# A change to a kernel

A Trainium2 kernel in raw Bass. Each change is traced through the code before it is run; then its result is given, and at the end why.

## The inputs

From the reference program:

~~~python
D_MODEL = 1024
BATCH = 1
SEQ = 256
DEPTH = 4
CHUNK = 64
N_MIXERS = 3
HEAD_DIM = 64
N_HEADS = D_MODEL // HEAD_DIM
D_FF = -(-8 * D_MODEL // (3 * 256)) * 256
RMS_EPS = 1e-6
ROPE_THETA = 10000.0
RW_DECAY_LORA = max(32, int(round(1.8 * D_MODEL ** 0.5 / 32)) * 32)
RW_AAA_LORA = max(32, int(round(1.8 * D_MODEL ** 0.5 / 32)) * 32)
RW_MV_LORA = max(32, int(round(1.3 * D_MODEL ** 0.5 / 32)) * 32)
RW_GATE_LORA = max(32, int(round(0.6 * D_MODEL ** 0.8 / 32)) * 32)
RW_GN_EPS = HEAD_DIM * 1e-5
SB_QBLOCK = 128
DS_TOPK_MAX = 256
DS_IDX_HEADS = 8
DS_IDX_DIM = 64
DS_QBLOCK = CHUNK
DS_IN_WIDTH = 3 * D_MODEL + DS_IDX_HEADS * DS_IDX_DIM + DS_IDX_DIM + DS_IDX_HEADS
N_RWKV = (DEPTH + 2) // 3
N_SB = (DEPTH + 1) // 3
N_DSA = DEPTH // 3
DEPTH_2 = 2
H_NA = 4
H_DIL = 6
H_GQ = 6
H_GKV = 2
NA_W = H_NA * HEAD_DIM
DIL_W = H_DIL * HEAD_DIM
GQ_W = H_GQ * HEAD_DIM
GKV_W = H_GKV * HEAD_DIM
D_MIX = NA_W + DIL_W + GQ_W
GRID_W = 64
NA_KH_MAX = 8
NA_KW = 16
def setup_inputs(seed=0):
    out = dict(first_inputs(seed))
    for name, value in second_inputs(seed + 1).items():
        if name != "x":
            out[name + "_2"] = value
    return out
def setup_inputs(seed=0):
    import zlib
    import numpy as np
    out = dict(_drawn_inputs(seed))
    spreads = {}
    factors = {'norm_ffn': 2.986,
     'rw_w1': 8.0,
     'rw_w2': 8.0,
     'rw_v0': 45.346,
     'rw_v1': 17.867,
     'rw_k_k': 4.075,
     'rw_ln_w': 5.504,
     'ds_q_norm': 8.0,
     'ds_k_norm': 8.0,
     'q_norm_g_2': 4.538,
     'k_norm_g_2': 4.429,
     'out_norm_g_2': 2.856,
     'norm2_g_2': 3.694,
     'conv_b_2': 5.477,
     'rw_v2': 6.867,
     'rpb_2': 3.196}
    for name, (base, spread) in spreads.items():
        noise = np.random.default_rng([zlib.crc32(name.encode()), seed]).standard_normal(out[name].shape)
        drawn = base * np.exp(spread * noise) if base else spread * noise
        out[name] = jnp.asarray(drawn.astype(out[name].dtype))
    for name, factor in factors.items():
        out[name] = (out[name] * factor).astype(out[name].dtype)
    return out
~~~

## The kernel

This version passes the check below. Parts that the changes do not touch are left out, as marked.

~~~python
import numpy as np
import concourse.bass as bass
from concourse import mybir
from contextlib import ExitStack, contextmanager
D, S, P = 1024, 256, 128
KT = D // P
NT = S // P
NH, HD = 16, 64
F_FF = 2816
FT = F_FF // P
CH = 64
N_SEL, IDX_HEADS = 64, 8
# ... lines 13 to 24 left out
for _n, _w in [("ones", P), ("eps", 1), ("gn_eps", 1), ("ident", P), ("tri", P), ("head_ones", P), ("head_mean", P),
               ("rot0", P), ("rot1", P), ("rot2", P), ("cos0", S), ("sin0", S), ("cos1", S), ("sin1", S),
               ("cos2", S), ("sin2", S), ("stick_neg", 3 * P), ("visible", 3 * P), ("dilated", 2 * S),
               ("scan_keep", S), ("rw_mask", 2 * CH), ("head_sum", 32), ("head_back", P), ("eye", CH),
               ("level0t", CH)] \
        + [(f"level{i}", CH) for i in range(6)]:
# ... lines 31 to 48 left out
class Steps:
# ... lines 50 to 57 left out
    def repeat(self, count, per, first=0):
        with self.eng.Fori(first, first + count) as i:
            before, self.off = self.n, i * per - first * per
            yield i
            assert self.n - before == per, (self.n - before, per)
        self.n, self.off = before + count * per, 0
# ... lines 64 to 82 left out
    tiles = us = ropes = 0
# ... lines 84 to 106 left out
def build_program(nc, layers, x_in, wa, wd, tab_in, vec_in, na_in, out):
# ... lines 108 to 113 left out
    with ctx:
        def sb(name, shape):
            return ctx.enter_context(nc.sbuf_tensor(name, shape, f32))
# ... lines 117 to 119 left out
        qkv = sb("qkv", [P, 32, S])
        vtok = sb("vtok", [P, NT, D])
        oT = sb("oT", [P, KT, S])
# ... lines 123 to 130 left out
        dec = sb("dec", [P, KT * S // CH, CH + 1])
# ... lines 132 to 155 left out
        B = [ctx.enter_context(nc.psum_tensor(f"bank{i}", [P, 512], f32)) for i in range(8)]
        sems = {}
        for n in ("const_loaded tab_loaded x_loaded x_added sq_ready ssum_ready std_ready h_ready a_used d_used "
                  "silu_ready "
                  "act_ready conv_ready dve_step act_step proj_evac vtok_done vtok_ready stored "
                  "z_done zm_ready ln_ready sp_ready suffix_done lg_ready p_ready pv_done ot_evac "
                  "e_done cos_ready k_padded s_done sm_ready nmx_ready e_ready pn_ready t_done pt_ready "
                  "nr_in nr_mm nr_std qk_ready idx_mm idx_relu idx_added na_loaded "
# ... lines 164 to 170 stand in the diff
                  "w_hi w_lo dn_hi dn_lo h_raw h_hi act_raw act_hi xm_raw xm_hi  o_hi o_ready "
                  "gu_ready down_done squared squares_summed first_summed out_done wi_mm wi_ready").split():
            sems[n] = ctx.enter_context(nc.semaphore(n))
# ... lines 174 to 176 left out
        block = ctx.enter_context(nc.Block())
# ... lines 178 to 183 left out
        CHN = S // CH
# ... lines 185 to 189 left out
        scb, sck = [part(c, 0, 2 * CH) for c in range(CHN)], [part(c, 1024, 2 * CH) for c in range(CHN)]
        Xc, XTc, Qc = [[part(c, a, CH) for c in range(CHN)] for a in (2048, 2560, 3072)]
        def by_chunk(t):
            return t.rearrange("p (c n d) -> p c n d", c=CHN, n=KT)
        bb_tok = by_chunk(hT[:, :, :].rearrange("p a b -> p (a b)"))
        v_tok = by_chunk(planes[:, 7, :])
        kb_tok = by_chunk(ring_d[:, :, :].rearrange("p a b -> p (a b)"))
# ... lines 197 to 202 left out
        rhs_, u_, state_, gn_t = rows64(0), rows64(2), rows64(4), rows64(6)
        factors = small[:, 0:32].rearrange("p (n c) -> p n c", n=KT)
        def tok(c):
            return slice(c * CH, (c + 1) * CH)
        def eight(t):
            return t.rearrange("p (n d) -> p n d", n=KT)
# ... lines 209 to 215 stand in the diff
        def y_part(i):
            if i < 3:
                return eight(chain_bank(i, "y")[:, :]), slice(0, KT), tok(i)
            n = slice(4 * (i - 3), 4 * (i - 3) + 4)
            return eight(B[2 if i == 3 else 0][:, :])[:, n, :], n, tok(3)
        def y_of(c, h, n):
            return eight(chain_bank(c, "y")[:, :])[h, n, :] if c < 3 else eight(B[2 if n < 4 else 0][:, :])[h, n, :]
        def half_rows(t, h):
            return t[:, 4 * h:4 * h + 4, :].rearrange("p a b -> p (a b)").rearrange("p (m t) -> p m t", t=CH)
        RW_OUT_BANKS = (4, 3, 5, 6)
        def rwkv_pe(pe, L, product):
# ... lines 227 to 232 left out
            def one(n, j, group, used=1):
# ... lines 234 to 237 left out
                else:
                    for p in range(4):
                        pe.wait_ge(s["xm_ready"], 24 * r + p + 1)
                        for k in (2 * p, 2 * p + 1):
                            ks, o = slice(k * P, (k + 1) * P), B[4][:, 0:S]
# ... lines 243 to 251 left out
            def spread(n):
                q, a = 32 * (n % 4), TAB["head_back"][0]
                cols = slice(n // 4 * S, (n // 4 + 1) * S)
# ... lines 255 to 270 left out
            def decay_rate(n):
                c, cols, b = slice(n * P, (n + 1) * P), slice(n % 2 * S, (n % 2 + 1) * S), 2 * (n // 2 % 2)
# ... lines 273 to 275 left out
                three(B[b][:, cols], w2a2, slice(0, 64), c, work_r[:, 7, :], work_r[:, 4, :])
                last = three(B[b + 1][:, cols], w2a2, slice(64, 128), c, work_r[:, 7, :], work_r[:, 4, :])
                if n in (1, 3, 5):
                    last.then_inc(s["lora2_mm"], 2)
                elif n == 7:
# ... lines 281 to 307 left out
            def gate_of(n):
                p, c = n % 2, slice(n * P, (n + 1) * P)
                if n >= 2:
                    pe.wait_ge(s["gate_ready"], 8 * r + n - 1)
                three(B[p][:, 0:S], g2a, slice(0, P), c, work_r[:, 4, :], work_r[:, 5, :], stop=False)
                last = three(B[p][:, 0:S], g2v2, slice(0, 32), c, work_r[:, 7, :], work_r[:, 6, :], start=False)
                if L["idx"]:
                    last = three(B[2 + p][:, 0:S], g2v2, slice(32, 64), c, work_r[:, 7, :], work_r[:, 6, :])
                if n < 7:
                    last.then_inc(s["gate_mm"], 1)
                else:
                    last.then_inc(s["a_used"], 2)
            for n in range(KT):
# ... lines 321 to 376 stand in the diff
                for n, h in each_head():
                    last = mm(b[h, n, :], scb[c][h, n, CH:2 * CH], ident_of(h), start=True, stop=True)
                last.then_inc(s[f"lx_mm{t}"], 1)
            def turned_zero(c):
                q, t = counts(c)
                pe.wait_ge(s["q_ready1"], 6 * q + 1)
                if c > 2:
# ... lines 384 to 390 stand in the diff
                for t in range(2):
                    if lv == 1:
                        pe.wait_ge(s[f"q_ready{t}"], 6 * q + 1)
                    else:
                        pe.wait_ge(s[f"xn_ready{t}"], 4 * q + lv - 1)
# ... lines 396 to 402 stand in the diff
                q = counts(a)[0]
                for t in range(2):
                    pe.wait_ge(s[f"q_ready{t}"], 6 * q + lv + 1)
                if lv == 1:
                    pe.wait_ge(s["xt_ready"], q + 1)
# ... lines 408 to 410 left out
                b0, b1 = [eight(level_bank(a + t, 1)[:, :]) for t in range(2)]
                for n, h in each_head():
                    o = other(h)
                    even = mm(b0[h, n, :], XTc[a][h, n, :], Qc[a][h, n, :], start=True, stop=True)
                    odd = mm(b1[h, n, :], XTc[a + 1][o, n, :], Qc[a + 1][o, n, :], start=True, stop=True)
                even.then_inc(s["xn_mm0"], 1)
                odd.then_inc(s["xn_mm1"], 1)
            def level_turned(a, lv):
# ... lines 419 to 421 left out
                b0, b1 = [eight(level_bank(a + t, 2)[:, :]) for t in range(2)]
                for n, h in each_head():
                    even = mm(b0[h, n, :], Xc[a][h, n, :], ident_of(h), start=True, stop=True)
                    odd = mm(b1[other(h), n, :], Xc[a + 1][h, n, :], ident_of(h), start=True, stop=True)
                even.then_inc(s["xt_mm0"], 1)
                odd.then_inc(s["xt_mm1"], 1)
            def last_turned(c):
                q, t = counts(c)
                pe.wait_ge(s[f"q_ready{t}"], 6 * q + 6)
                pe.wait_ge(s[f"xtn_ready{t}"], (5 + t) * q + 4 + t)
                b = eight(level_bank(c, 2)[:, :])
# ... lines 433 to 476 stand in the diff
                last.then_inc(s["y_mm"], 1)
            def state(c):
                b = eight(chain_bank(c, "s")[:, :])
                if c < 2:
# ... lines 481 to 494 stand in the diff
                b, n, t = y_part(i)
                pe.wait_ge(s["y_ready"], 5 * r + i + 1)
                mm(b, T("head_mean"), oT[:, n, t], start=True, stop=True).then_inc(s["gn_mu"], 1)
# ... lines 498 to 501 left out
            def out_unit(k):
# ... lines 503 to 505 left out
                for m in range(KT):
                    o, ms = B[RW_OUT_BANKS[m // 2]][:, (m % 2) * S:(m % 2 + 1) * S], slice(m * P, (m + 1) * P)
                    mm(o, w[:, 0, ms], x[:, 0, k, :], start=(k == 0 and m % 2 == 0), stop=False, skip_group_check=True)
                    mm(o, w[:, 0, ms], x[:, 1, k, :], start=False, stop=False, skip_group_check=True)
                    last = mm(o, w[:, 1, ms], x[:, 0, k, :], start=False, stop=(k == KT - 1), skip_group_check=True)
# ... lines 511 to 513 left out
            def bonus_sum(i):
                pe.wait_ge(s["rk_ready"], 8 * r + 2 * i + 2)
                if i >= 2:
# ... lines 517 to 528 stand in the diff
            bonus_sum(1)
            level_product(0, 1)
            turned_zero(1)
            bonus_sum(2)
# ... lines 533 to 542 stand in the diff
            level_zero(2)
            level_zero(3)
            solve(0)
            level_product(2, 1)
            outputs_known(0)
            turned_zero(3)
            state(0)
# ... lines 550 to 557 stand in the diff
            solve(1)
            level_product(2, 3)
            level_turned(2, 2)
# ... lines 561 to 566 left out
            right(2)
# ... lines 568 to 571 left out
            head_square(1)
            last_turned(2)
            last_turned(3)
# ... lines 575 to 582 stand in the diff
            head_square(2)
            outputs(3)
            head_mean(3)
# ... lines 586 to 590 left out
        def rwkv_act(act, L, A, hi, root_table, inverse_root, step):
# ... lines 592 to 604 left out
            def evac(n, k, row):
                act.wait_ge(s["a_used"], u + n + 1)
                return A(qkv[:, row, :], B[4 + k % 4][:, 0:S], ACT.Copy).then_inc(s["proj_evac"], 1)
# ... lines 608 to 629 left out
            def rates(n):
                b, cols = 2 * (n // 2 % 2), slice(n % 2 * S, (n % 2 + 1) * S)
# ... lines 632 to 636 left out
                A(qkv[:, n, :], B[b + 1][:, cols], ACT.Sigmoid, bias=V(f"a0_{j}", n)).then_inc(s["lora2_ready"], 1)
            def falling(h):
                act.wait_ge(s["cum_done"], 8 * r + 4 * h + 4)
                A(dec[:, 16 * h:16 * h + 16, 1:CH + 1], half_rows(cum, h), ACT.Exp, scale=-KAPPA)
# ... lines 641 to 698 left out
            def key_factor(n):
                A(qkv[:, n, :], qkv[:, n, :], ACT.Identity, bias=small[:, 56 + n:57 + n], scale=V(f"k_a_{j}", n))\
# ... lines 701 to 713 left out
            def tokens(i):
                c, k = i % CHN, i // CHN
                act.wait_ge(s["tok_mm"], 12 * r + i + 1)
                if i == 8:
                    act.wait_ge(s["rq_done"], r + 1)
                A((v_tok, kb_tok, bb_tok)[k][:, c, :, :], eight(B[i % 4][:, :]), ACT.Copy)\
                    .then_inc(s["tok_ready"], 1)
            def copy_x(c, lv):
                q, t = 2 * r + c // 2, c % 2
                act.wait_ge(s[f"xn_mm{t}"], 4 * q + lv)
                A(Xc[c], eight(level_bank(c, 1)[:, :]), ACT.Copy).then_inc(s[f"xn_ready{t}"], 1)
            def copy_turned(c, lv):
                q, t = 2 * r + c // 2, c % 2
                act.wait_ge(s[f"xt_mm{t}"], (5 + t) * q + lv + t)
                A(XTc[c], eight(level_bank(c, 2)[:, :]), ACT.Copy).then_inc(s[f"xtn_ready{t}"], 1)
            def copy_rhs(c):
                act.wait_ge(s["rhs_mm"], 4 * r + c + 1)
                A(rhs_, eight(chain_bank(c, "r")[:, :]), ACT.Copy).then_inc(s["rhs_ready"], 1)
            def copy_u(c):
# ... lines 733 to 736 left out
                A(u_, eight(chain_bank(c, "r")[:, :]), ACT.Copy, scale=-1.0).then_inc(s["u_ready"], 1)
            def copy_y(i):
                b, n, t = y_part(i)
                act.wait_ge(s["y_mm"], 5 * r + i + 1)
                A(oT[:, n, t], b, ACT.Copy).then_inc(s["y_ready"], 1)
            def centred_square(i):
# ... lines 743 to 746 left out
                A(gn_t[:, n, :], oT[:, n, t], ACT.Square).then_inc(s["gn_sq"], 1)
# ... lines 748 to 750 left out
                inverse_root(gn_t[:, n, :], b, T("gn_eps"), 1.0, s["gn_std"])
            def o_high(c):
                act.wait_ge(s["o_raw"], 5 * r + c + 1)
# ... lines 754 to 760 stand in the diff
            act.wait_ge(s["gate_ready"], 8 * r + 8)
            copy_turned(1, 0)
            for lv in range(1, 5):
# ... lines 764 to 769 left out
                if j == 0 and lv > 2:
                    h = slice(4 * lv - 12, 4 * lv - 8)
                    A(v_first[:, h, :].rearrange("p a b -> p (a b)"),
                      qkv[:, 4 * lv + 4:4 * lv + 8, :].rearrange("p a b -> p (a b)"), ACT.Copy)
# ... lines 774 to 822 left out
            for h in range(2):
                act.wait_ge(s["o_raw"], 5 * r + 4 + h)
                last = A(rw_o_split[:, 0, 4 * h:4 * h + 4, tok(3)], oT[:, 4 * h:4 * h + 4, tok(3)], ACT.Copy)
# ... lines 826 to 828 left out
        def rwkv_dve(dve, L, v, step, lo, add_banks):
# ... lines 830 to 858 left out
            def rows(a, h):
                return qkv[:, a + 4 * h:a + 4 * h + 4, :].rearrange("p a b -> p (a b)").rearrange("p (m t) -> p m t", t=CH)
# ... lines 861 to 866 left out
            def removal_key(n):
                dve.wait_ge(s["kk_spread"], 8 * r + 8)
                v.scalar_tensor_tensor(out=qkv[:, 24 + n, :], in0=qkv[:, 8 + n, :], scalar=V(f"k_k_{j}", n),
# ... lines 870 to 932 left out
            g = slice(0, 64 if j else 32)
# ... lines 934 to 942 left out
            def values(h):
                return qkv[:, 16 + 4 * h:20 + 4 * h, :].rearrange("p a b -> p (a b)")
# ... lines 945 to 953 left out
            for h in range(2):
# ... lines 955 to 957 left out
                ins = v.tensor_tensor(half_rows(oT, h), rows(0, h), rows(24, h), ALU.mult)
# ... lines 959 to 964 left out
            for h in range(2):
                dve.wait_ge(s["dec_ready"], 2 * r + h + 1)
                last = v.tensor_tensor(half_rows(oT, h), half_rows(oT, h), half_rows(cum, h), ALU.mult)
# ... lines 968 to 972 left out
            for h in range(2):
                step.did(v.tensor_tensor(rows(24, h), rows(24, h), dec[:, 16 * h:16 * h + 16, 0:CH], ALU.mult))
            step.did(v.tensor_scalar(small[:, 0:32].unsqueeze(2), dec[:, :, CH:CH + 1], 1.0, None, ALU.mult))
            if j:
# ... lines 977 to 979 left out
                last.then_inc(s["v_final"], 1)
# ... lines 981 to 990 left out
            for n in range(KT):
                dve.wait_ge(s["proj_evac"], L["proj"] + 17 + n)
                v.scalar_tensor_tensor(out=sq[:, n, :], in0=hT[:, n, :], scalar=V(f"r_k_{j}", n), in1=qkv[:, 8 + n, :],
                                       op0=ALU.mult, op1=ALU.mult).then_inc(s["rk_ready"], 1)
                if n in (3, 7):
                    h = n // 4
                    dve.wait_ge(s["rk_ready"], 8 * r + n + 1)
# ... lines 998 to 1000 left out
                    last = v.tensor_tensor(rows(0, h), half_rows(hT, h), dec[:, 16 * h:16 * h + 16, 1:CH + 1], ALU.mult)
                    if h:
# ... lines 1003 to 1016 stand in the diff
                        v.tensor_tensor(XTc[c], lt, wide("level0t", CH, KT), ALU.mult).then_inc(s["xt_ready"], 1)
            def factor(c, lv):
                q, t = 2 * r + c // 2, c % 2
                dve.wait_ge(s[f"lx_mm{t}"], 6 * q + lv + 1)
                v.tensor_tensor(Qc[c] if lv else Xc[c], eight(level_bank(c, 0)[:, :]), wide(f"level{lv}", CH, KT),
                                ALU.mult).then_inc(s[f"q_ready{t}"], 1)
            def carry(c):
                dve.wait_ge(s["st_mm"], 3 * r + c + 1)
                v.tensor_tensor(state_, eight(chain_bank(c, "s")[:, :]),
                                factors[:, :, c:c + 1].broadcast_to([P, KT, CH]), ALU.mult).then_inc(s["st_ready"], 1)
            def bonus(i):
                dve.wait_ge(s["rk_sum"], 4 * r + i + 1)
                q2 = sq[:, 2 * i:2 * i + 2, :].rearrange("p a b -> p (a b)")
                v.tensor_tensor(q2, B[6 + i % 2][:, :], qkv[:, 16 + 2 * i:18 + 2 * i, :].rearrange("p a b -> p (a b)"),
                                ALU.mult).then_inc(s["bonus_ready"], 1)
            def gated(n):
                dve.wait_ge(s["bonus_ready"], 4 * r + n // 2 + 1)
                step.did(v.scalar_tensor_tensor(out=sq[:, n, :], in0=sq[:, n, :], scalar=V(f"ln_b_{j}", n),
                                                in1=gate[:, n, :], op0=ALU.add, op1=ALU.mult))
            def centre(i):
                b, n, t = y_part(i)
                dve.wait_ge(s["gn_mu"], 5 * r + i + 1)
                v.tensor_tensor(oT[:, n, t], oT[:, n, t], b, ALU.subtract).then_inc(s["gn_c"], 1)
            def gained(i):
                b, n, t = y_part(i)
                dve.wait_ge(s["gn_sq"], 5 * r + i + 1)
                dve.wait_ge(s["gain_ready"], 8 * r + 8)
                step.did(v.tensor_tensor(oT[:, n, t], oT[:, n, t], extra[:, n, t], ALU.mult))
            def normed(i):
# ... lines 1046 to 1048 left out
                step.did(v.tensor_tensor(oT[:, n, t], oT[:, n, t], gn_t[:, n, :], ALU.mult))
                step.settle()
                v.tensor_tensor(oT[:, n, t], oT[:, n, t], sq[:, n, t], ALU.add).then_inc(s["o_raw"], 1)
            def o_low_of(c):
# ... lines 1053 to 1061 stand in the diff
            bonus(1)
            factor(0, 1)
            factor(1, 1)
# ... lines 1065 to 1074 stand in the diff
            factor(3, 0)
            factor(2, 1)
            factor(3, 1)
# ... lines 1078 to 1108 left out
            for h in range(2):
                dve.wait_ge(s["o_hi"], 8 * L["mixers"] + 4 * h + 4)
                o = slice(4 * h, 4 * h + 4)
                v.tensor_tensor(rw_o_split[:, 1, o, tok(3)], oT[:, o, tok(3)],
                                rw_o_split[:, 0, o, tok(3)].bitcast(f32), ALU.subtract).then_inc(s["o_ready"], 4)
# ... lines 1114 to 1132 left out
        def v_pair(t):
            return qkv[:, 16 + t, :]
        hT_flat = hT[:, :, :].rearrange("p a b -> p (a b)")
        def keys_of(kind, qt):
            if kind == "dsa":
                return slice(0, P) if qt == 0 else slice(P, 3 * P)
            return slice(qt * S, (qt + 1) * S)
# ... lines 1140 to 1165 left out
        def att_pe(pe, L, unit, norm):
            mm, kind, u = nc.tensor.matmul, L["kind"], L["u"]
            f, N, lag, H = FIRST[kind], PROJ[kind], LAG[kind], L["heads"]
            tiles = L["tiles"] + (5 if kind == "dsa" else 0)
# ... lines 1170 to 1183 left out
            def index_weights():
                pe.wait_ge(s["proj_evac"], L["proj"] + 1)
                for qt in range(NT):
                    last = nc.tensor.transpose(B[0][:, 8 * qt:8 * qt + 8], qkv[0:8, 29, qt * P:(qt + 1) * P],
                                               T("ident")[0:8, 0:8])
                last.then_inc(s["wi_mm"], 1)
            def index_rope(n):
# ... lines 1191 to 1193 left out
                mm(norm_rope_bank(L, n)[:, S:2 * S], T("rot0"), qkv[:, 28 - (5 - n) % 5, :], start=True, stop=True)\
                    .then_inc(s["nr_mm"], 1)
            def index_pair(j):
# ... lines 1197 to 1201 left out
                for qt in range(NT):
                    for e in range(2):
                        h = slice(HD * e, HD * e + HD)
                        last = mm(B[e][:, keys_of(kind, qt)], qkv[h, 24 + j, qt * P:(qt + 1) * P],
                                  qkv[h, 28, 0:(qt + 1) * P], start=True, stop=True)
                last.then_inc(s["idx_mm"], 2)
            def norm_rope(i):
                b, rope = norm_rope_bank(L, tiles - L["tiles"] + i), rope_of(kind, i // 2)
                pe.wait_ge(s["nr_in"], H + i + 1)
                if tiles + i - 1 > L["tiles"]:
# ... lines 1212 to 1216 left out
            def turn_v(t):
                pe.wait_ge(s["proj_evac"], L["proj"] + unit_at(kind, 2, t) + 1)
                for st in range(NT):
                    last = nc.tensor.transpose(turn_bank(kind, t)[:, st * P:(st + 1) * P],
                                               qkv[:, 16 + t, st * P:(st + 1) * P], T("ident"))
                last.then_inc(s["vtok_done"], 1)
            def turn_last_v():
                pe.wait_ge(s["proj_evac"], L["proj"] + N)
                for t in (6, 7):
                    for st in range(NT):
                        last = nc.tensor.transpose(turn_bank(kind, t)[:, st * P:(st + 1) * P],
                                                   qkv[:, 16 + t, st * P:(st + 1) * P], T("ident"))
                last.then_inc(s["vtok_done"], 2)
            def scores(t):
# ... lines 1231 to 1233 left out
                elif kind == "dsa":
# ... lines 1235 to 1237 left out
                for qt in range(NT):
                    for e in range(2):
                        h = slice(HD * e, HD * e + HD)
                        keys = slice(0, (qt + 1) * P if kind == "dsa" else S)
                        last = mm(B[e][:, keys_of(kind, qt)], qkv[h, t, qt * P:(qt + 1) * P], qkv[h, 8 + t, keys],
# ... lines 1243 to 1258 left out
            def pv(t):
                pe.wait_ge(s["pt_ready"], H + 2 * t + 2)
                pv_free(t)
                for st in range(NT):
                    for e in range(2):
                        h = slice(HD * e, HD * e + HD)
                        a = P if kind == "dsa" and st else 0
                        last = mm(pv_bank(L, t)[h, a:S], v_pair(t)[:, st * P + HD * e:st * P + HD * e + HD],
                                  turned(e)[:, st * S:(st + 1) * S - a], start=(st == 0), stop=(st == NT - 1),
                                  skip_group_check=True)
# ... lines 1269 to 1274 left out
            def segment_sum(seg):
# ... lines 1276 to 1279 left out
                elif seg == 1:
# ... lines 1281 to 1284 left out
            def out_unit(k):
# ... lines 1286 to 1288 left out
                for m in range(KT):
                    if k == 0 and m % 2 == 0:
                        bank_free(OUT_BANKS[kind][m // 2])
                    o, ms = B[OUT_BANKS[kind][m // 2]][:, (m % 2) * S:(m % 2 + 1) * S], slice(m * P, (m + 1) * P)
                    mm(o, w[:, 0, ms], x[:, 0, k, :], start=(k == 0 and m % 2 == 0), stop=False, skip_group_check=True)
                    mm(o, w[:, 0, ms], x[:, 1, k, :], start=False, stop=False, skip_group_check=True)
                    last = mm(o, w[:, 1, ms], x[:, 0, k, :], start=False, stop=(k == KT - 1), skip_group_check=True)
# ... lines 1296 to 1298 left out
            def bank_free(b):
# ... lines 1300 to 1308 left out
                elif b in (2, 7):
                    pe.wait_ge(s["qk_ready"], tiles + 15 + (b == 7))
            def z(t):
# ... lines 1312 to 1314 left out
                for e in range(2):
                    h = slice(HD * e, HD * e + HD)
                    mm(B[e][:, 0:S], qkv[h, 8 + t, 0:P], qkv[h, t, :], start=True, stop=True)
                for e in range(2):
                    h = slice(HD * e, HD * e + HD)
                    last = mm(B[e][:, S:S + P], qkv[h, 8 + t, P:S], qkv[h, t, P:S], start=True, stop=True)
                last.then_inc(s["z_done"], 2)
            def suffix(h):
# ... lines 1323 to 1326 left out
                mm(b[:, 0:S], T("tri"), soft_(h)[:, 0:S], start=True, stop=False, skip_group_check=True)
                mm(b[:, P:S], T("ones"), soft_(h)[:, S:384], start=False, stop=True, skip_group_check=True)
                mm(b[:, S:384], T("tri"), soft_(h)[:, S:384], start=True, stop=True,
                   skip_group_check=True).then_inc(s["suffix_done"], 1)
            def stick_pv(t):
# ... lines 1332 to 1334 left out
                for e in range(2):
                    h = slice(HD * e, HD * e + HD)
                    mm(o[h, :], v_pair(t)[:, HD * e:HD * e + HD], logit_(2 * t + e)[:, 0:S], start=True, stop=False,
                       skip_group_check=True)
                for e in range(2):
                    h = slice(HD * e, HD * e + HD)
                    last = mm(o[h, P:S], v_pair(t)[:, P + HD * e:P + HD * e + HD], logit_(2 * t + e)[:, S:384],
                              start=False, stop=True, skip_group_check=True)
                last.then_inc(s["pv_done"], 2)
            for n in range(N + OUT_SLOTS[kind][-1] + 1):
                if n < N:
                    one(n)
                elif n - N in OUT_SLOTS[kind]:
# ... lines 1348 to 1394 left out
        def att_act(act, L, A, hi, root, step, inverse_root):
            kind, H = L["kind"], L["heads"]
            f, N, lag = FIRST[kind], PROJ[kind], LAG[kind]
            tiles, gain = L["tiles"] + (5 if kind == "dsa" else 0), f"gain{GAIN_OF[kind] + L['idx']}"
            def norm_rope_in(i):
# ... lines 1400 to 1403 left out
                A(squared(i), qkv[:, row, :], ACT.Square)
                A(gained_(i), qkv[:, row, :], ACT.Copy, scale=V(gain, row)).then_inc(s["nr_in"], 1)
            def norm_rope_root(i):
                act.wait_ge(s["nr_mm"], tiles + i + 1)
                inverse_root(root_(i), norm_rope_bank(L, tiles - L["tiles"] + i)[:, 0:S], T("eps"), 1.0, s["nr_std"])
# ... lines 1409 to 1426 left out
            def out_pair(t):
                act.wait_ge(s["pv_done"], 2 * L["pairs"] + 2 * t + 2)
                if kind == "multi":
                    A(sq[:, t, :], pv_bank(L, t), ACT.Square).then_inc(s["on_sq"], 1)
                    A(qkv[:, t, :], pv_bank(L, t), ACT.Copy).then_inc(s["ot_evac"], 1)
# ... lines 1432 to 1439 left out
            def segment_high(seg):
                for n in range(*SEGMENTS[seg]):
                    act.wait_ge(s["on_ready"], 8 * L["multis"] + n + 1)
                    A(x_split[2][:, 0, n, :], qkv[:, n, :], ACT.Copy).then_inc(s["o_hi"], 1)
# ... lines 1444 to 1527 left out
        def att_dve(dve, L, v, step, lo, rms_inverse, add_banks):
            kind, H, r = L["kind"], L["heads"], L["multis"]
            f, N, lag = FIRST[kind], PROJ[kind], LAG[kind]
            tiles = L["tiles"] + (5 if kind == "dsa" else 0)
            M = 8 * L["mixers"]
            def evac(n):
# ... lines 1534 to 1536 left out
                v.tensor_tensor(qkv[:, row, :], unit_bank(n)[:, 0:S], inv_rms(), ALU.mult).then_inc(s["proj_evac"], 1)
            def index_factors():
                dve.wait_ge(s["wi_mm"], 1)
                v.tensor_scalar(small[:, 16:32], B[0][:, 0:16], IDX_HEADS ** -0.5 * HD ** -0.5, None, ALU.mult)\
# ... lines 1541 to 1554 left out
                    step.did(v.tensor_tensor(t1, norm_rope_bank(L, tiles - L["tiles"] + i)[:, S:2 * S],
                                             T("sin" + rope), ALU.mult))
# ... lines 1557 to 1868 left out
        def _(act):
# ... lines 1870 to 1881 left out
            def inverse_root(dst, src, bias, scale, sem):
# ... lines 1883 to 2099 left out
def constants():
# ... lines 2101 to 2108 left out
    same = i[:, None] // HD == i[None, :] // HD
# ... lines 2110 to 2149 left out
    count = sum(((delta % dd == 0) & (delta // dd <= (w // 2) // dd)).astype(np.int64)
# ... lines 2151 to 2153 left out
    row, col = i[:, None] % CH, np.arange(CH)[None, :]
# ... lines 2155 to 2158 left out
    for lv in range(6):
# ... lines 2160 to 2263 left out
~~~

## The check

Each version is built for the chip and then run in the instruction-level simulator with its race detector on. The run must end, and the outputs must be finite and agree with the reference within bounds. A version can fail by a data race, a semaphore race, a deadlock, NaN or inf, wrong values, a read of memory that it has not written, or a refusal by the build. The simulator fills memory that was never written with NaN and refuses most reads of bytes that still belong to an earlier tile.

## Change 1, to the kernel above

~~~diff
--- before.py
+++ after.py
@@ -164,7 +164,7 @@
                   "on_sq on_sum on_std on_ready "
                   "xx_ready xm_ready lora1_mm lora1_hi lora1_ready lora2_mm lora2_ready kk_sq kk_sum kk_std kk_inv kk_spread kk_done "
                   "cum_done dec_ready dec_edge k_done bb_done kb_done rq_done a_read ka_rest kf_ready v1_mm gate_hi gate_in gate_mm gate_ready v_scaled "
-                  "v_final rk_ready rk_sum bonus_ready gain_ready tok_mm tok_ready score_mm score_ready lt_ready xt_ready "
+                  "v_final rk_ready rk_sum bonus_ready gain_ready tok_mm tok_ready score_mm score_ready lt_ready xt_ready tok_side parts_done "
                   "lx_mm0 lx_mm1 q_ready0 q_ready1 xn_mm0 xn_mm1 xn_ready0 xn_ready1 xt_mm0 xt_mm1 xtn_ready0 xtn_ready1 "
                   "rhs_mm rhs_ready u_mm u_ready st_mm st_ready y_mm y_ready gn_mu gn_c gn_sq gn_var gn_std "
                   "o_raw rw_hi "
@@ -209,7 +209,7 @@
         def level_bank(c, j):
             return B[3 * (c % 2) + j]
         def score_bank(c, i):
-            return level_bank(c, i % 3) if c < 2 else B[6 + i % 2]
+            return level_bank(c, i % 3) if c < 2 else B[6 + c % 2]
         def chain_bank(c, what):
             return B[{"r": 6, "s": 6, "y": 7}[what]] if c < 2 else B[{"r": 6, "s": 0, "y": 7}[what]] if c == 2 \
                 else B[1]
@@ -321,56 +321,66 @@
                 gate_of(n)
             for m in range(1, 8):
                 one(22 + m, 16 + m, 5)
-            def each_head():
-                for n in range(KT):
+            def each_head(count=KT):
+                for n in range(count):
                     for e in range(2):
                         yield n, slice(HD * e, HD * e + HD)
             def other(h):
                 return slice(HD, P) if h.start == 0 else slice(0, HD)
+            def side(c, h):
+                return other(h) if c % 2 else h
             def ident_of(h):
                 return T("ident")[h, h]
+            def parted(k):
+                pe.wait_ge(s["parts_done"], 5 * r + k)
             def to_tokens(i):
-                c, j = i % CHN, i // CHN
                 if i >= 4:
-                    pe.wait_ge(s["tok_ready"], 12 * r + i - 3)
-                b = eight(B[i % 4][:, :])
+                    pe.wait_ge(s["tok_ready"], 8 * r + (i - 2 if i < 8 else i // 2 + 1))
+                if i >= 8:
+                    pe.wait_ge(s["tok_side"], 4 * r + (i - 6) // 2)
+                b0, b1 = eight(B[i % 4][:, :]), eight(B[i % 4 + 1][:, :])
                 for n, h in each_head():
-                    src = (qkv[h, 16 + n, tok(c)], qkv[h, 8 + n, tok(c)], oT[h, n, tok(c)])[j]
-                    last = mm(b[h, n, :], src, ident_of(h), start=True, stop=True)
-                last.then_inc(s["tok_mm"], 1)
+                    def block(c):
+                        return (qkv[h, 16 + n, tok(c)], qkv[h, 8 + n, tok(c)], oT[h, n, tok(c)])[i // CHN]
+                    even = mm(b0[h, n, :], block(i % CHN), ident_of(h), start=True, stop=True)
+                    odd = mm(b1[other(h), n, :], block(i % CHN + 1), ident_of(h), start=True, stop=True)
+                even.then_inc(s["tok_mm"], 1)
+                odd.then_inc(s["tok_mm"], 1)
             pe.wait_ge(s["gate_ready"], 8 * r + 8)
             if L["idx"]:
                 pe.wait_ge(s["v_final"], 1)
-            for i in range(4):
+            for i in (0, 2):
                 to_tokens(i)
             pe.wait_ge(s["kb_done"], r + 1)
-            for i in range(4, 8):
+            for i in (4, 6):
                 to_tokens(i)
             pe.wait_ge(s["bb_done"], r + 1)
-            for i in range(8, 12):
+            for i in (8, 10):
                 to_tokens(i)
             def counts(c):
                 return 2 * r + c // 2, c % 2
-            def score_part(c, i):
-                g = 4 * (c - 2) + i
-                if g in (0, 1):
-                    pe.wait_ge(s["bonus_ready"], 4 * r + 3 + g)
-                elif g > 1:
-                    pe.wait_ge(s["score_ready"], 16 * r + 7 + g)
+            def score_part(a, i):
+                if a:
+                    if i == 0:
+                        pe.wait_ge(s["bonus_ready"], 4 * r + 4)
+                    else:
+                        pe.wait_ge(s["score_ready"], 16 * r + 8 + 2 * i)
                 elif i == 3:
-                    pe.wait_ge(s["score_ready"], 16 * r + 4 * c + 1)
-                b = score_bank(c, i)[:, :].rearrange("p (n t) -> p n t", n=4)
-                for n in range(4):
-                    for h in (slice(0, HD), slice(HD, P)):
-                        m = 4 * (i % 2) + n
-                        left = qkv[h, 8 + m, tok(c)] if i >= 2 else oT[h, m, tok(c)]
-                        last = mm(b[h, n, :], left, qkv[h, m:m + 25:24, tok(c)], start=True, stop=True)
-                last.then_inc(s["score_mm"], 1)
+                    pe.wait_ge(s["score_ready"], 16 * r + 2)
+                b0, b1 = [score_bank(a + t, i)[:, :].rearrange("p (n t) -> p n t", n=4) for t in range(2)]
+                for n, h in each_head(4):
+                    m = 4 * (i % 2) + n
+                    def left(c):
+                        return qkv[h, 8 + m, tok(c)] if i >= 2 else oT[h, m, tok(c)]
+                    even = mm(b0[h, n, :], left(a), qkv[h, m:m + 25:24, tok(a)], start=True, stop=True)
+                    odd = mm(b1[other(h), n, :], left(a + 1), qkv[h, m:m + 25:24, tok(a + 1)], start=True, stop=True)
+                even.then_inc(s["score_mm"], 1)
+                odd.then_inc(s["score_mm"], 1)
             def level_zero(c):
                 q, t = counts(c)
                 pe.wait_ge(s["lt_ready"], 4 * r + c + 1)
                 if c < 2:
-                    pe.wait_ge(s["score_ready"], 16 * r + 4 * c + 4)
+                    pe.wait_ge(s["score_ready"], 16 * r + 7 + c)
                 else:
                     pe.wait_ge(s[f"q_ready{t}"], 6 * q)
                 b = eight(level_bank(c, 0)[:, :])
@@ -384,7 +394,7 @@
                     pe.wait_ge(s["xtn_ready1"], 6 * q)
                 b = eight(level_bank(c, 2)[:, :])
                 for n, h in each_head():
-                    last = mm(b[other(h), n, :], Xc[c][h, n, :], ident_of(h), start=True, stop=True)
+                    last = mm(b[h, n, :], Xc[c][other(h), n, :], ident_of(other(h)), start=True, stop=True)
                 last.then_inc(s["xt_mm1"], 1)
             def level_product(a, lv):
                 q = counts(a)[0]
@@ -396,7 +406,8 @@
                 b0, b1 = [eight(level_bank(a + t, 0)[:, :]) for t in range(2)]
                 for n, h in each_head():
                     even = mm(b0[h, n, :], scb[a][h, n, CH:2 * CH], Xc[a][h, n, :], start=True, stop=True)
-                    odd = mm(b1[other(h), n, :], scb[a + 1][h, n, CH:2 * CH], Xc[a + 1][h, n, :], start=True, stop=True)
+                    o = other(h)
+                    odd = mm(b1[o, n, :], scb[a + 1][h, n, CH:2 * CH], Xc[a + 1][h, n, :], start=True, stop=True)
                 even.then_inc(s["lx_mm0"], 1)
                 odd.then_inc(s["lx_mm1"], 1)
             def level_update(a, lv):
@@ -433,44 +444,55 @@
                 for n, h in each_head():
                     last = mm(b[h, n, :], Qc[c][h, n, :], XTc[c][h, n, :], start=True, stop=True)
                 last.then_inc(s[f"xt_mm{t}"], 1)
-            def right(c):
+            def right(c, first=True, second=True):
                 b = eight(chain_bank(c, "r")[:, :])
-                if c == 0:
-                    pe.wait_ge(s["score_ready"], 16 * r + 16)
-                if c in (1, 2):
-                    pe.wait_ge(s["st_ready"], 3 * r + c)
-                for n, h in each_head():
-                    last = mm(b[other(h) if c % 2 else h, n, :], sck[c][h, n, CH:2 * CH], v_tok[h, c, n, :],
-                              start=(n == 0), stop=(c == 0), skip_group_check=True)
-                if c:
+                if first:
+                    if c == 0:
+                        pe.wait_ge(s["score_ready"], 16 * r + 16)
+                    if c in (1, 2):
+                        pe.wait_ge(s["st_ready"], 3 * r + c)
+                    for n, h in each_head():
+                        g = side(c, h)
+                        last = mm(b[h, n, :], sck[c][g, n, CH:2 * CH], v_tok[g, c, n, :],
+                                  start=(n == 0), stop=(c == 0), skip_group_check=True)
+                    if c % 2:
+                        last.then_inc(s["parts_done"], 1)
+                if c and second:
+                    if c % 2:
+                        parted(c if c == 1 else 4)
                     pe.wait_ge(s["st_ready"], 3 * r + c)
                     for n, h in each_head():
-                        last = mm(b[other(h) if c % 2 else h, n, :], qkv[h, 24 + n, tok(c)], state_[h, n, :],
+                        last = mm(b[h, n, :], qkv[h, 24 + n, tok(c)], state_[h, n, :],
                                   start=False, stop=True, skip_group_check=True)
-                last.then_inc(s["rhs_mm"], 1)
+                if second:
+                    last.then_inc(s["rhs_mm"], 1)
             def solve(c):
                 q, t = counts(c)
                 pe.wait_ge(s["rhs_ready"], 4 * r + c + 1)
                 pe.wait_ge(s[f"xtn_ready{t}"], (5 + t) * (q + 1))
                 b = eight(chain_bank(c, "r")[:, :])
                 for n, h in each_head():
-                    g = other(h) if c % 2 else h
-                    last = mm(b[h, n, :], XTc[c][g, n, :], rhs_[g, n, :], start=True, stop=True)
+                    last = mm(b[side(c, h), n, :], XTc[c][h, n, :], rhs_[h, n, :], start=True, stop=True)
                 last.then_inc(s["u_mm"], 1)
             def outputs_known(c):
                 if c in (1, 2):
                     pe.wait_ge(s["gn_std"], 5 * r + c)
-                for n, h in each_head():
-                    mm(y_of(c, h, n), v_tok[h, c, n, :], sck[c][h, n, 0:CH],
-                       start=(n == 0 or (c == 3 and n == 4)), stop=False, skip_group_check=True)
                 if c:
                     for n, h in each_head():
-                        mm(y_of(c, h, n), state_[h, n, :], qkv[h, n, tok(c)], start=False, stop=False,
-                           skip_group_check=True)
+                        last = mm(y_of(c, h, n), state_[h, n, :], qkv[h, n, tok(c)],
+                                  start=(n == 0 or (c == 3 and n == 4)), stop=False, skip_group_check=True)
+                    if c % 2:
+                        last.then_inc(s["parts_done"], 1)
+                        parted(2 if c == 1 else 5)
+                for n, h in each_head():
+                    g = side(c, h)
+                    mm(y_of(c, h, n), v_tok[g, c, n, :], sck[c][g, n, 0:CH],
+                       start=(c == 0 and n == 0), stop=False, skip_group_check=True)
             def outputs(c):
                 pe.wait_ge(s["u_ready"], 4 * r + c + 1)
                 for n, h in each_head():
-                    last = mm(y_of(c, h, n), u_[h, n, :], scb[c][h, n, 0:CH], start=False, stop=True,
+                    g = side(c, h)
+                    last = mm(y_of(c, h, n), u_[g, n, :], scb[c][g, n, 0:CH], start=False, stop=True,
                               skip_group_check=True)
                     if c == 3 and n == 3 and h.start:
                         last.then_inc(s["y_mm"], 1)
@@ -481,14 +503,19 @@
                     pe.wait_ge(s["u_ready"], 4 * r + c + 1)
                 if c:
                     for n, h in each_head():
-                        mm(b[h, n, :], ident_of(h), state_[h, n, :], start=(n == 0), stop=False,
-                           skip_group_check=True)
+                        last = mm(b[h, n, :], ident_of(h), state_[h, n, :], start=(n == 0), stop=False,
+                                  skip_group_check=True)
+                    if c == 1:
+                        last.then_inc(s["parts_done"], 1)
+                        parted(3)
                 for n, h in each_head():
-                    mm(b[h, n, :], kb_tok[h, c, n, :], v_tok[h, c, n, :], start=(c == 0 and n == 0), stop=False,
+                    g = side(c, h)
+                    mm(b[h, n, :], kb_tok[g, c, n, :], v_tok[g, c, n, :], start=(c == 0 and n == 0), stop=False,
                        skip_group_check=True)
                 pe.wait_ge(s["u_ready"], 4 * r + c + 1)
                 for n, h in each_head():
-                    last = mm(b[h, n, :], bb_tok[h, c, n, :], u_[h, n, :], start=False, stop=True,
+                    g = side(c, h)
+                    last = mm(b[h, n, :], bb_tok[g, c, n, :], u_[g, n, :], start=False, stop=True,
                               skip_group_check=True)
                 last.then_inc(s["st_mm"], 1)
             def head_mean(i):
@@ -517,12 +544,12 @@
                     pe.wait_ge(s["bonus_ready"], 4 * r + i - 1)
                 mm(B[6 + i % 2][:, :], T("head_ones"), sq[:, 2 * i:2 * i + 2, :].rearrange("p a b -> p (a b)"),
                    start=True, stop=True).then_inc(s["rk_sum"], 1)
-            pe.wait_ge(s["tok_ready"], 12 * r + 12)
+            pe.wait_ge(s["tok_ready"], 8 * r + 8)
+            pe.wait_ge(s["tok_side"], 4 * r + 4)
             pe.wait_ge(s["rq_done"], r + 1)
             pe.wait_ge(s["proj_evac"], L["proj"] + 24)
-            for c in (0, 1):
-                for i in range(4):
-                    score_part(c, i)
+            for i in range(4):
+                score_part(0, i)
             level_zero(0)
             level_zero(1)
             bonus_sum(0)
@@ -533,10 +560,9 @@
             bonus_sum(3)
             for lv in range(1, 5):
                 level_update(0, lv)
-                score_part(2 + (lv - 1) // 2, (lv - 1) % 2 * 2)
+                score_part(2, lv - 1)
                 level_product(0, lv + 1)
                 level_turned(0, lv)
-                score_part(2 + (lv - 1) // 2, (lv - 1) % 2 * 2 + 1)
             last_turned(0)
             last_turned(1)
             right(0)
@@ -550,8 +576,9 @@
             level_update(2, 1)
             outputs(0)
             level_product(2, 2)
+            right(1, second=False)
             level_turned(2, 1)
-            right(1)
+            right(1, first=False)
             head_mean(0)
             level_update(2, 2)
             head_square(0)
@@ -575,8 +602,9 @@
             solve(2)
             outputs_known(2)
             state(2)
+            right(3, second=False)
             outputs(2)
-            right(3)
+            right(3, first=False)
             head_mean(2)
             solve(3)
             outputs_known(3)
@@ -754,7 +782,7 @@
                 A(rw_o_split[:, 0, :, tok(c)], oT[:, :, tok(c)], ACT.Copy).then_inc(s["rw_hi"], 1)
             def gain(n):
                 A(extra[:, n, :], gate[:, n, :], ACT.Copy, scale=V(f"ln_w_{j}", n)).then_inc(s["gain_ready"], 1)
-            for i in range(12):
+            for i in (0, 1, 2, 3, 4, 6, 8, 10):
                 tokens(i)
             root_table()
             act.wait_ge(s["rq_done"], r + 1)
@@ -1003,14 +1031,19 @@
                         last.then_inc(s["rq_done"], 1)
             def wide(name, width, n):
                 return T(name).unsqueeze(1).broadcast_to([P, n, width])
+            def tokens(i):
+                dve.wait_ge(s["tok_mm"], 12 * r + i + 1)
+                dve.wait_ge(s["rq_done"], r + 1)
+                v.tensor_scalar((kb_tok, bb_tok)[i // 8][:, i % CHN, :, :], eight(B[i % 4][:, :]), 1.0, None, ALU.mult)\
+                    .then_inc(s["tok_side"], 1)
             def mask(c, i):
-                dve.wait_ge(s["score_mm"], 16 * r + 4 * c + i + 1)
+                dve.wait_ge(s["score_mm"], 16 * r + 8 * (c // 2) + 2 * i + c % 2 + 1)
                 v.tensor_tensor((scb, sck)[i // 2][c][:, 4 * (i % 2):4 * (i % 2) + 4, :],
                                 score_bank(c, i)[:, :].rearrange("p (n t) -> p n t", n=4),
                                 wide("rw_mask", 2 * CH, 4), ALU.mult).then_inc(s["score_ready"], 1)
                 if i == 1:
                     lt = scb[c][:, :, CH:2 * CH]
-                    dve.wait_ge(s["score_ready"], 16 * r + 4 * c + 2)
+                    dve.wait_ge(s["score_ready"], 16 * r + 8 * (c // 2) + c % 2 + 3)
                     v.tensor_tensor(lt, lt, wide("eye", CH, KT), ALU.add).then_inc(s["lt_ready"], 1)
                     if c % 2 == 0:
                         dve.wait_ge(s["lt_ready"], 4 * r + c + 1)
@@ -1053,9 +1086,11 @@
                 dve.wait_ge(s["rw_hi"], 3 * r + c + 1)
                 v.tensor_tensor(rw_o_split[:, 1, :, tok(c)], oT[:, :, tok(c)],
                                 rw_o_split[:, 0, :, tok(c)].bitcast(f32), ALU.subtract)
-            for c in (0, 1):
-                for i in range(4):
-                    mask(c, i)
+            for i in (5, 7, 9, 11):
+                tokens(i)
+            for i in range(4):
+                mask(0, i)
+                mask(1, i)
             factor(0, 0)
             factor(1, 0)
             bonus(0)
@@ -1065,10 +1100,10 @@
             bonus(2)
             bonus(3)
             for lv in range(1, 5):
-                mask(2 + (lv - 1) // 2, (lv - 1) % 2 * 2)
+                mask(2, lv - 1)
                 factor(0, lv + 1)
                 factor(1, lv + 1)
-                mask(2 + (lv - 1) // 2, (lv - 1) % 2 * 2 + 1)
+                mask(3, lv - 1)
                 gated(2 * lv - 2)
                 gated(2 * lv - 1)
             factor(2, 0)
~~~

### Trace

1. Hunks, in order.
- Names: semaphores `tok_side` and `parts_done` are added.
- `score_bank` puts chunk 2 in B6 and chunk 3 in B7.
- `to_tokens` does two chunks per call in B[i%4] and B[i%4+1], the odd chunk into the opposite half. `tok_ready` now counts 8 per layer.
- `score_part` does a pair; the `level_zero` thresholds move.
- `turned_zero` and `level_product` are respelled.
- `right`, `solve`, `outputs_known`, `outputs` and `state` use `side`, with `parts_done` between row-half changes.
- The PE schedule moves half of `right(1)` and of `right(3)` earlier.
- ACT takes tokens 0,1,2,3,4,6,8,10. DVE takes 5,7,9,11 with `tensor_scalar`.
- The `mask` thresholds and order change.

2. Token banks. Calls are i=0,2,4,6,8,10.
- i=4 waits `tok_ready` 2 (tokens 0,1; B0,B1). i=6 waits 4 (tokens 2,3; B2,B3).
- i=8 waits `tok_ready` 8//2+1=5, the fifth ACT token, which is token 4, and `tok_side` 1, token 5.
- i=10 waits 6 (token 6) and 2 (token 7).
- Scores wait 8 and 4, everything. `tok_mm` still totals 12, even then odd.

Every reuse has both readers behind it.

3. DVE tokens. `(kb_tok, bb_tok)[i // 8]` gives kb for 5,7 and bb for 9,11; `i % CHN` gives 1,3,1,3. Input is one PSUM tensor [128,8,64] and output is SBUF, legal on VectorE. Could `rq_done` block? It is incremented by the earlier DVE loop, which waits `proj_evac` up to `L["proj"] + 24`. Those projections precede `to_tokens` on PE and ACT evacuates them before its tokens, so no cycle appears in the printed lines. The wait also orders the write of hT (`bb_tok`) after `half_rows(hT, h)` is read.

4. Halves for odd chunks. Call a buffer P if head half h lies at h, S if it lies opposite.
- Tokens: `b1[other(h), n, :]` makes v, kb and bb S. Scores: `b1[other(h)...]` makes scb and sck S.
- `level_zero` keeps location, so X is S. `turned_zero` writes b[h] from `Xc[c][other(h)]`, so XT is P.
- `level_product` reads scb[h] and Xc[h] and writes at `o`, so Q is P.
- `level_update` reads XT[o], Q[o] (both P) and writes b1[h], so X is S again. `level_turned` makes XT P. `last_turned` takes Q P and XT P, leaving P.
- `right`: sck[g] and v_tok[g] into b[h] give P; the second part, qkv[h] and state_[h], gives P. `solve` reads XT[h] and rhs_[h] and writes `side`, so u is S.
- `outputs` reads u_[g] and scb[g]; `state` reads kb[g], v[g], bb[g], u_[g] and writes b[h], P.

5. Score counts. In `mask`, c=0,i=0 needs 1; c=1,i=0 needs 2; c=2,i=1 needs 8+2+0+1=11; c=3,i=3 needs 8+6+1+1=16. This matches even/odd increments. `score_ready` runs (0,0)=1, (1,0)=2, (0,1)=3, (1,1)=4. The lt wait is 3 for c=0 and 4 for c=1. In the second pair (2,0)=9, (3,0)=10, (2,1)=11, (3,1)=12, and the lt waits are 11 and 12. `lt_ready` still rises in chunk order.

6. Score banks. i=3 reuses B0 and B3 after `score_ready` 2, both i=0 masks. `level_zero(0)` waits 7=(0,3) and `level_zero(1)` waits 8=(1,3). In the second pair, i=0 waits `bonus_ready` 4, so B6 and B7 are free; i=1,2,3 wait 10,12,14, each being both masks of i-1. `right(0)` waits 16 before B6, which also frees B7 for `outputs_known(0)`.

7. Does the lv loop lock? PE: update, score pair, product. DVE: mask(2), two factors, mask(3). At lv=1 DVE passes mask(2,0) at `score_mm` 9, then the factors need product 2, which PE issues after the score pair without waiting on DVE's mask(3,0). At lv=2 PE wants 10, delivered after those factors. It progresses, and so does lv=4 with 14. mask(3,0) now writes scb[3] two levels earlier; the address map `part` is left out, so nothing is claimed about an alias.

8. Row tiles. The Trainium skill's PSUM page says that two TensorE writes from different row tiles into one bank and quadrant at once collide, with software left to order them. Token and score odd products map rows h to other(h), so each quadrant of b1 sees one row half.
- `right(1)`: rows g then rows h in B6, with `parted(1)` between.
- `outputs_known(1)`: rows h then g in B7, `parted(2)`; `outputs(1)` stays on g.
- `state(1)`: ident rows h, `parted(3)`, then g for kb and bb.
- `right(3)`: B1, `parted(4)`. `outputs_known(3)`: B2 and B0, `parted(5)`.
- `solve(1)` writes rows h to other(h) after `rhs_ready`, so B6 has been drained.

`parts_done` is attached to the matmul itself, hence a completion signal.

9. Numbering of `parts_done`: right(1)=1, then 2 and 3 need `outputs_known(1)` before `state(1)`. Those calls fall in lines left out; chunks 0 and 2 print that order. right(3)=4 and outputs_known(3)=5 are printed in order. Five per layer agrees with `5 * r + k`.

10. Moved halves. `right(1, second=False)` waits `st_ready` 1 before B6, so carry(0) has read it. Could that wait, now before `level_turned(2, 1)`, lock? carry(0) needs `state(0)`, issued earlier; `level_turned` feeds ACT's XTc copy and PE, with no printed DVE reader. `right(3, second=False)` writes B1 after `state(2)`, which has a wait on `u_ready` 3 inside it. B1's last X copy was required by the level-5 product leading to `last_turned(2)`. B1 is free.

11. Start flags. State now goes first: start at n==0, and at n==4 for c=3, whose n 4..7 are in B0. Known products then use start only for c==0. Both halves start their own quadrants, so no partial sum is cleared. For c > 0, `right` starts in its first half and stops in its second.

12. Weighing. No printed line fails. The riskiest accesses are the row-half changes inside accumulation groups, closed by `parted(...)` after `last.then_inc(s["parts_done"], 1)`. Next come the DVE writes into `bb_tok`, closed by the `rq_done` wait. Residual doubt lies in the hidden chunk-1 call order and the hidden address map. The forecast is that it passes.

Verdict before the run: it passes the check (chance of passing: 85 in 100).

### Result

The version passed the check. It also gave the right result on a Trainium2 chip.

## Why change 1 passed

A near version failed with a data race:

~~~text
PsumBankConflict: PSUM bank conflict (core 0): PE WRITE(bank6) and the earlier PE WRITE(bank6) both use PSUM bank 6, partitions 64-95, and nothing orders them: the earlier instruction is PE instruction #1160 and engine PE is only synchronized with PE instructions through #1126. PSUM collision: two Tensor Engine matmuls from different row tiles (stationary operands at SBUF partitions 0 and 64, tiling mode 64x64) write the same PSUM bank quadrant (partitions 64-127 and 64-127) without ordering. The PE array runs different row tiles of one tiling mode concurrently; on trn2 this is NRT error 1004 (PSUM_COLLISION) at 4 or more fp32 columns per matmul and silently wrong sums at 1-2 columns.
[cut]
~~~

From that version to this one:

~~~diff
--- before.py
+++ after.py
@@ -210,5 +210,5 @@
             return B[3 * (c % 2) + j]
         def score_bank(c, i):
-            return level_bank(c, i % 3) if c < 2 else B[6 + i % 2]
+            return level_bank(c, i % 3) if c < 2 else B[6 + c % 2]
         def chain_bank(c, what):
             return B[{"r": 6, "s": 6, "y": 7}[what]] if c < 2 else B[{"r": 6, "s": 0, "y": 7}[what]] if c == 2 \
~~~

The place that could break most easily is the paired `score_part(2, i)`. One loop issues `even` into `b0[h, n, :]` and `odd` into `b1[other(h), n, :]`, with no wait between them. That is safe only if `b0` and `b1` are different banks. `B[6 + c % 2]` gives chunk 2 B6 and chunk 3 B7, so each quadrant of each bank receives one row half.

In the near version `B[6 + i % 2]` ignores the chunk, so both names are one bank: B6 for i = 0 and 2, B7 for i = 1 and 3. In B6, partitions 64-127 then receive `odd` from rows 0-63 and `even` from rows 64-127. The message reports exactly this: bank 6, stationary operands at partitions 0 and 64, nothing ordering them. The pair is likely in i = 0, the first use of B6 by this function. Both chunks would also write the same columns, so scores would be overwritten (values not run).

The kernel before the change held the old expression safely. It did one chunk per call, mapped rows h to partitions h, and waited on `score_ready` before reusing a bank.

The rule, that different row tiles must not write one bank and quadrant at once, is in the message and in the Trainium skill's PSUM page. The chip run passed for this version; the near version on a chip is not run.

The trace in hindsight. The row-tile check in step 8 decided it: "each quadrant of b1 sees one row half". That holds for chunks 2 and 3 because step 1 put them in B6 and B7, but the trace never said that `b0` and `b1` must differ, and it named the `parted(...)` changes as the riskiest instead.

The counts recompute: `tok_ready` 2, 4, 5, 6; mask waits 1, 2, 11, 16; second-pair waits 10, 12, 14; five `parts_done` per layer.

Steps 3, 7 and 9 rested partly on left-out lines: ACT's evacuations, the map `part`, and the chunk-1 call order. The pass settles the last two for the simulator, and the chip result was right as well.

To carry over. When a loop over one chunk becomes a loop that interleaves two chunks with swapped row halves, evaluate the bank helper for both chunks at every i and require different banks, or, where the chunks write different columns of one bank, a completion wait or an explicit drain between the row tiles.
